# A change to a kernel

A Trainium2 kernel in raw Bass. Each change is traced through the code before it is run; then its result is given, and at the end why.

## The inputs

From the reference program:

~~~python
D_MODEL = 2048
BATCH = 1
SEQ = 512
DEPTH = 1
D_MIX = D_MODEL
NSA_HEADS = 8
NSA_KV_HEADS = 2
NSA_GROUP = NSA_HEADS // NSA_KV_HEADS
NSA_HEAD_DIM = 128
NSA_WIDTH = NSA_HEADS * NSA_HEAD_DIM
NSA_KV_WIDTH = NSA_KV_HEADS * NSA_HEAD_DIM
CMP_BLOCK = 32
CMP_STRIDE = 16
SLC_BLOCK = 64
SLC_TOP_N = 16
WINDOW = 512
SLC_QBLK = 64
WIN_QBLK = 128
RWKV_WIDTH = D_MIX - NSA_WIDTH
RWKV_HEAD_DIM = 64
RWKV_HEADS = RWKV_WIDTH // RWKV_HEAD_DIM
DECAY_LORA = 64
AAA_LORA = 64
SHIFT_COLS = 3 * RWKV_WIDTH + DECAY_LORA + AAA_LORA
NUM_BUCKETS = 32
MAX_DISTANCE = 1024
NORM_EPS = 1e-6
RWKV_GN_EPS = 64e-5
COL_Q = NSA_WIDTH
COL_KV = 6 * NSA_KV_WIDTH
COL_GATE = 3 * NSA_HEADS
COL_ZA = NSA_WIDTH
COL_ZB = RWKV_WIDTH
IN_COLS = COL_Q + COL_KV + COL_GATE + COL_ZA + SHIFT_COLS + COL_ZB
DEPTH_2 = 2
CHUNK = 64
Q_BLOCK = 128
N_MIXERS = 2
EPS = 1e-6
A_HEADS = 16
A_NOPE = 128
A_ROPE = 64
A_QK = A_NOPE + A_ROPE
A_V = 128
A_Q_LORA = 512
A_KV_LORA = 512
A_WIDTH = A_HEADS * A_V
def setup_inputs(seed=0):
    out = dict(first_inputs(seed))
    for name, value in second_inputs(seed + 1).items():
        if name != "x":
            out[name + "_2"] = value
    return out
def setup_inputs(seed=0):
    import zlib
    import numpy as np
    out = dict(_drawn_inputs(seed))
    spreads = {}
    factors = {'cmp_pos_k': 8.0,
     'rwkv_ln_b': 3.672,
     'a_norm_2': 8.0,
     'a_q_norm_2': 8.0,
     'a_kv_norm_2': 8.0,
     'a_q_gain_2': 8.0,
     'a_k_gain_2': 8.0,
     'b_norm_2': 4.89,
     'b_q_gain_2': 8.0,
     'b_k_gain_2': 8.0,
     'b_lambda_q2_2': 36.07,
     'b_lambda_k2_2': 9.693,
     'b_subln_2': 178.058,
     'b_lambda_q1_2': 2.824,
     'b_lambda_k1_2': 5.071}
    for name, (base, spread) in spreads.items():
        noise = np.random.default_rng([zlib.crc32(name.encode()), seed]).standard_normal(out[name].shape)
        drawn = base * np.exp(spread * noise) if base else spread * noise
        out[name] = __import__('jax').numpy.asarray(drawn.astype(out[name].dtype))
    for name, factor in factors.items():
        out[name] = (out[name] * factor).astype(out[name].dtype)
    return out
~~~

## The kernel

This version passes the check below. Parts that the changes do not touch are left out, as marked.

~~~python
from contextlib import ExitStack, contextmanager
import numpy as np
import concourse.bass as bass
from concourse import mybir
F32 = mybir.dt.float32
F32R = mybir.dt.float32r
I32 = mybir.dt.int32
ALU = mybir.AluOpType
ACT = mybir.ActivationFunctionType
AX = mybir.AxisListType.X
P = 128
T = 512
TB = T // P
D = 2048
KT = D // P
# ... lines 16 to 22 left out
NPAIR = RW // P
# ... lines 24 to 47 left out
    at, out = 0, {}
# ... lines 49 to 57 left out
        at, w = cols[name]
# ... lines 59 to 101 left out
        at = base
# ... lines 103 to 120 left out
class Kernel:
# ... lines 122 to 124 left out
        at = [aligned(nc)]
# ... lines 126 to 133 left out
        self.XHT, self.XLT = ([x[:, c, :] for c in range(KT)] for x in (self.XH, self.XL))
# ... lines 135 to 141 left out
        at = aligned(nc)
# ... lines 143 to 145 left out
        at = aligned(nc)
# ... lines 147 to 172 left out
    def sem(self, name):
        if self.scoped is None:
            return self.ctx.enter_context(self.nc.semaphore(name))
        self.scoped.append(self.nc.alloc_semaphore(name=name))
# ... lines 177 to 185 left out
        at, n = self.cc[name]
# ... lines 187 to 190 left out
        at, out = 0, []
# ... lines 192 to 200 left out
def param_parts(d):
# ... lines 202 to 206 left out
    for b, table in ((0, ROWS0), (1, ROWS1)):
        at = 0
        for name, n in table:
            if name in ("q_gain", "k_gain"):
                src = d[f"a_{name}_2"]
                parts = [(0, 0, src[0:1, 0:P]), (1, 0, src[0:1, P:192]), (1, 64, src[0:1, P:192])]
            elif name == "lam":
                parts = [(i, 0, d[x][0:1, :]) for i, x in enumerate(
                    ("b_lambda_q1_2", "b_lambda_k1_2", "b_lambda_q2_2", "b_lambda_k2_2"))]
            elif name in ("pos_k", "pos_v"):
                parts = [(0, 0, d["cmp_" + name][0, :, :])]
            else:
                v = d[plain[name]]
                v = v[0, :, :].rearrange("h n -> (h n)") if name == "r_k" else v[0, :]
                parts = [(0, 0, v.rearrange("(r c) -> r c", c=P))]
# ... lines 222 to 224 left out
def start(k, st, res_out):
    nc, d, B, C = k.nc, k.d, k.PSB, k.c
    _, xa, tm, dg, ra, cols = k.arena(8 * T, TB * D, 4 * T, TB * P, 2 * P, 16)
# ... lines 228 to 235 left out
    parts = param_parts(d)
# ... lines 237 to 254 left out
    with nc.Block() as block:
        @block.sync
        def _(sp):
            split = k.cc["bones"][0]
            sp.dma_start(k.C[:, 0:split], d["consts"][:, 0:split]).then_inc(small, 16)
# ... lines 260 to 268 left out
            sp.dma_start(k.C[:, split:], d["consts"][:, split:]).then_inc(c_in, 16)
# ... lines 270 to 282 left out
        def _(pe):
# ... lines 284 to 302 left out
            st.pair(pe, (0, 1), PAIR, k.XHT, k.XLT, 0, True, False, ready)
            st.pair(pe, (2, 3), PAIR, k.XHT, k.XLT, 8, False, True, ready)
            pe.wait_ge(r_in, 16 * (len(parts) - 1))
# ... lines 306 to 379 left out
class Stream:
    def __init__(self, k, tag):
# ... lines 382 to 384 left out
        self.s_high, self.s_low, self.s_used = (k.sem(f"{tag}_w_{x}") for x in ("high", "low", "used"))
# ... lines 386 to 388 left out
    def add(self, w, c0, k0, nk, width=P):
        return self.pieces(nk, [(w[k0 * P:(k0 + nk) * P, c0:c0 + width], width)])
    def pieces(self, nk, parts):
        n = len(self.units)
        self.filled[n % 4] += 16 * len(parts)
        self.units.append((parts, nk, sum(width for _, width in parts), self.filled[n % 4]))
        return n
    def used(self, eng, n):
        if n in self.by:
            self.by[n](eng)
        else:
            eng.wait_ge(self.s_used, sum(1 for m in range(n + 1) if m not in self.by))
    def shaped(self, ring, n):
        _, nk, width, _ = self.units[n]
        return ring[n % 4][:, 0:nk * width].rearrange("p (k n) -> p k n", n=width)
# ... lines 404 to 408 left out
        at = 0
# ... lines 410 to 419 left out
    def split_low(self, dve, n):
        if n >= len(self.units):
# ... lines 422 to 440 stand in the diff
        mm = self.nc.tensor.matmul
        for n in units:
            pe.wait_ge(self.s_low, n + 1)
        for c in range(nk):
            ready(k0 + c)
            for n, bank in zip(units, banks):
                wh, wl = self.shaped(self.high, n)[:, c, :], self.shaped(self.low, n)[:, c, :]
                mm(bank[:, :], wh, xh[k0 + c], start=(start and c == 0), stop=False)
                mm(bank[:, :], wh, xl[k0 + c], start=False, stop=False)
                last = mm(bank[:, :], wl, xh[k0 + c], start=False, stop=(stop and c == nk - 1))
                if c == nk - 1:
                    last.then_inc(self.s_used, 1)
    def features(self, pe, n, out, at, xh, xl, k0):
        nk = self.units[n][1]
# ... lines 455 to 457 left out
        for c in range(nk):
            wh, wl = high[:, c, at:at + P], low[:, c, at:at + P]
            mm(out, wh, xh[k0 + c], start=(c == 0), stop=False)
            mm(out, wh, xl[k0 + c], start=False, stop=False)
            last = mm(out, wl, xh[k0 + c], start=False, stop=(c == nk - 1))
        return last
    def tokens(self, pe, n, bank, blocks, xh, xl, k0, start=True, stop=True):
        _, nk, width, _ = self.units[n]
# ... lines 466 to 468 left out
        for j, tb in enumerate(blocks):
            out, t = bank[:, j * width:(j + 1) * width], slice(tb * P, (tb + 1) * P)
            for c in range(nk):
                mm(out, xh[k0 + c][:, t], high[:, c, :], start=(start and j == 0 and c == 0), stop=False)
                mm(out, xl[k0 + c][:, t], high[:, c, :], start=False, stop=False)
                last = mm(out, xh[k0 + c][:, t], low[:, c, :], start=False, stop=(stop and j == len(blocks) - 1 and c == nk - 1))
        return last
def layer1_tiles(st, w):
# ... lines 477 to 486 left out
    for h in range(NH):
        if h + 1 < NH:
            order.append(("query", Q0 + h + 1, (h + 1) * P))
        order.append(("za", ZA0 + h, c_za + h * P))
        order += feats[2 * h:2 * h + 2]
    first = len(order)
# ... lines 493 to 495 left out
        for _, _, c0 in order[0:2]:
# ... lines 497 to 500 left out
    return order, first
class Room:
    def __init__(self, k, at):
        self.at = [0, 0, at]
# ... lines 505 to 518 left out
def nsa(k, st, tiles, ntile, res_out):
    nc, d = k.nc, k.d
    B, C = k.PSB, k.c
# ... lines 522 to 532 left out
    Z, EV, S = room.tiles(2), room.tiles(2), room.tiles(3)
# ... lines 534 to 546 left out
    FBK = (6, 7)
# ... lines 548 to 551 left out
    h_mm, c_c, s_s, hb, o_mm, o_c = (k.sem("cmp_" + x) for x in ("hidden", "const", "sigmoid", "silu", "out", "copied"))
# ... lines 553 to 574 left out
    def last_unit(n):
        return max(unit_at(m) for m in range(n + 1) if unit_at(m) is not None)
    with nc.Block() as block:
        @block.sync
        def _(sp):
            extra = {}
            def later(u, f):
                extra.setdefault(u, []).append(f)
# ... lines 583 to 595 left out
            def store(t):
                sp.wait_ge(evac_d, t + 1)
                j = features.index(t) % 2
                sp.dma_start(k.PROJ[tiles[t][1], :, :], EV[:, j, :]).then_inc(ev_out[j], 16)
# ... lines 600 to 654 left out
        def _(pe):
            mm = nc.tensor.matmul
            def unit(u):
                t = u // 2
                if u % 2 == 0 and t >= 2:
                    pe.wait_ge(evac_d, t - 1)
                st.matmuls(pe, u, B[FBK[t % 2]], k.XHT, k.XLT, 8 * (u % 2), u % 2 == 0, u % 2 == 1)
# ... lines 662 to 762 left out
        def _(act):
# ... lines 764 to 769 left out
            def sigmoid(t):
                kind, c, _ = tiles[t]
                act.wait_ge(st.s_used, 2 * t + 2)
                bank = B[FBK[t % 2]]
                if kind == "gates":
                    A(TM[0:NGATE, :], bank[0:NGATE, :], ACT.Sigmoid).then_inc(a_sig, 1)
                    return
                h = c - ZA0
                if h >= 2:
                    act.wait_ge(s_out, h - 1)
                A(Z[:, h % 2, :], bank[:, :], ACT.Sigmoid).then_inc(a_sig, 1)
# ... lines 781 to 828 left out
        def _(dve):
            V = nc.vector
            TTn, STT, TS = V.tensor_tensor, V.scalar_tensor_tensor, V.tensor_scalar
            def evac(t):
                kind, c, _ = tiles[t]
                dve.wait_ge(st.s_used, 2 * t + 2)
                bank = B[FBK[t % 2]][:, :]
                if kind == "cmp":
                    out = KV[t // 2][:, t % 2, :]
                elif kind == "keys":
                    out = KK[:, (c - KS0) // 4, c % 2, :]
                elif kind == "values":
                    n = 2 * ((c - VS0) // 4) + c % 2
                    if n >= 2:
                        dve.wait_ge(v_t, n - 1)
                    out = EV[:, n % 2, :]
                elif kind == "query":
                    h = c - Q0
                    if h >= 2:
                        dve.wait_ge(s_mm, NI * (h - 1))
                    elif h == 0:
                        dve.wait_ge(h_mm, 2)
                    out = Q[:, h % 2, :]
                elif kind == "feature":
                    m = features.index(t)
                    if m >= 2:
                        dve.wait_ge(ev_out[m % 2], 16 * (m // 2))
                    else:
                        dve.wait_ge(v_t, 4)
                    out = EV[:, m % 2, :]
                else:
                    dve.wait_ge(a_sig, sigmoids.index(t) + 1)
                    if kind == "gates":
                        V.tensor_copy(TM[0:NGATE, :], TM[0:NGATE, :]).then_inc(evac_d, 1)
                    else:
                        z = Z[:, (c - ZA0) % 2, :]
                        TTn(z, bank, z, ALU.mult).then_inc(evac_d, 1)
                    return
                V.tensor_copy(out, bank).then_inc(evac_d, 1)
# ... lines 868 to 940 left out
            for t in range(SET):
                evac(t)
# ... lines 943 to 945 left out
                for f in after.get(t, ()):
# ... lines 947 to 950 left out
            for n in range(NALL):
# ... lines 952 to 955 left out
                if u is not None and n:
                    st.split_low(dve, u + 3)
                if t is not None:
                    evac(t)
# ... lines 960 to 965 left out
class Marks:
    def __init__(self, k, tag, **order):
# ... lines 968 to 970 left out
        self.next = dict.fromkeys(order, 0)
    def wait(self, eng, i, *steps):
        for s in steps if i >= 0 else ():
            e, name = s.split(".")
# ... lines 975 to 979 left out
def rwkv(k, st, tiles, first, OU):
# ... lines 981 to 1005 left out
    TT = take(2 * T).rearrange("p (h j c f) -> p h j c f", h=2, j=2, f=CH)
# ... lines 1007 to 1011 left out
    EV = room.tiles(2)
    NL = len(LEVELS)
    C, B = k.c, k.PSB
# ... lines 1015 to 1023 left out
    S = Marks(k, "rwkvs",
              pool=[f"lot{l}" for l in levels],
              pe=[f"{x}{h}{l}" for l in levels[:-1] for x in "xt" for h in halves] + ["uv"] + [f"{x}{h}{NL - 1}" for x in "xt" for h in halves] + ["pt0", "pt1", "gt", "h", "y", "q"] + [f"s{c}" for c in range(1, NCH - 1)] + ["yf"],
              act=[f"xc{h}{l}" for l in levels for h in halves] + ["uvc", "ptc0", "ptc1"],
              dve=[f"{x}{h}{l}" for l in levels[:-1] for h in halves for x in ("ta", "tb")] + [f"tb{h}{NL - 1}" for h in halves] + ["gti0", "gti1", "hb0", "hb1"] + [f"su{c}" for c in range(1, 4)] + ["qt0", "qt1"] + [f"su{c}" for c in range(4, NCH - 1)])
    E = Marks(k, "rwkvy", pe=["cen", "var", "vt"], act=["yy0", "yy", "sqy", "yc", "vsqrt", "vb", "xh"], dve=["ve", "vrec", "yn", "yb", "yz", "xl"])
# ... lines 1030 to 1032 left out
    evac_d, a_sig, o_spill, x_back = (k.sem("rwkv_" + x) for x in ("evacuated", "sigmoid", "spilled", "x_back"))
    xa_back = [k.sem(f"rwkv_xa_back{j}") for j in range(2)]
    FBK = 4
# ... lines 1036 to 1041 stand in the diff
    assert first + PRE + sum(NT) == len(tiles)
    where = {c: t for t, (_, c, _) in enumerate(tiles)}
    sigmoids = [t for t in range(first, len(tiles)) if tiles[t][0] == "zb"]
    def root_bank(i):
        return B[6] if i + 2 < NPAIR else B[7]
    def unit(i, j):
# ... lines 1048 to 1053 stand in the diff
    def blk(b):
        return slice(b * P, (b + 1) * P)
# ... lines 1056 to 1067 left out
    with nc.Block() as block:
        @block.sync
        def _(sp):
            def load(i):
                N.wait(sp, i - 1, "pe.bs", "dve.wc")
                for c0 in (R0, K0, V0):
                    if where[c0 + i] >= first:
# ... lines 1075 to 1079 left out
            def gate(i):
                E.wait(sp, i - 1, "dve.xl")
# ... lines 1082 to 1088 left out
            def store(t):
                sp.wait_ge(evac_d, t - first + 1)
                m = (t - first) % 2
                sp.dma_start(k.PROJ[tiles[t][1], :, :], EV[:, m, :]).then_inc(s_store[m], 16)
            def spill(i):
                E.wait(sp, i, "dve.xl")
                for x, buf in enumerate((SQ, Z)):
                    sp.dma_start(k.MIXD[x][NPAIR + i, :, :], buf).then_inc(o_spill, 16)
            for u in range(2 * first, 2 * (first + PRE)):
                st.load(sp, u + 4)
                if u % 2 == 0 and u > 2 * first:
                    store(u // 2 - 1)
            store(first + PRE - 1)
            for i in range(NPAIR):
                if i + 1 < NPAIR:
                    load(i + 1)
# ... lines 1105 to 1120 stand in the diff
                    back(1, 0, 4, xa_back[0])
                    S.wait(sp, i, "pe.y")
                    back(0, 4, NPAIR, xa_back[1])
                    S.wait(sp, i, "pe.s4")
                    back(1, 4, NPAIR, xa_back[1])
# ... lines 1126 to 1134 left out
            for m in range(2):
                sp.wait_ge(s_store[m], 16 * ((len(tiles) - first + 1 - m) // 2))
        @block.gpsimd
        def _(pool):
            for i in range(NPAIR):
                for l in levels:
                    if l == 1:
                        G.wait(pool, i, "act.gf0", "act.gf1")
                        S.wait(pool, i - 1, f"pe.x1{NL - 1}")
                    elif l > 2:
                        S.wait(pool, i, f"pe.x1{l - 2}")
                    S.did(nc.gpsimd.tensor_tensor(LOT[l % 2], GF, lev(l + 1), ALU.mult), "pool", f"lot{l}")
        @block.tensor
        def _(pe):
# ... lines 1149 to 1154 left out
            def crossed(cs, f):
                for c2 in cs:
                    for p, e in ((0, 0), (1, 1), (0, 1), (1, 0)):
# ... lines 1158 to 1174 stand in the diff
                    elif n == 1:
# ... lines 1176 to 1182 stand in the diff
                    pe.wait_ge(evac_d, j // 2)
                st.matmuls(pe, u, B[FBK], k.XHT, k.XLT, 8 * (u % 2), u % 2 == 0, u % 2 == 1)
# ... lines 1185 to 1209 left out
            def token_major(i, x, bank, src, ready, free):
                N.wait(pe, i, ready, free)
                for c2 in range(TB):
                    last = nc.tensor.transpose(B[bank][:, blk(c2)], src[:, blk(c2)], C("ident"))
# ... lines 1214 to 1226 left out
            def gram(i, j):
# ... lines 1228 to 1232 left out
                for c2 in (2 * j, 2 * j + 1):
                    for n in range(2):
                        last = []
                        for p, e in ((0, 0), (1, 1), (1, 0), (0, 1)):
                            c, at = 2 * c2 + p, 4 * CH * (c2 % 2) + 2 * CH * n
                            last.append(mm(B[2 + e][rows(p), at:at + 2 * CH], (SQN, LW)[n][rows(e), tok(c)], AR[rows(e), :, tok(c)], start=True, stop=True))
# ... lines 1239 to 1277 left out
            def solved(i):
# ... lines 1279 to 1312 left out
            def from_state(i):
# ... lines 1314 to 1318 left out
                S.did(last, "pe", "yf")
            def centred(i):
                E.wait(pe, i, "act.yy")
                if i + 1 < NPAIR:
                    N.wait(pe, i + 1, "dve.bon")
                else:
                    S.wait(pe, i, "act.uvc")
                    E.wait(pe, i - 1, "dve.yn")
                E.did(mm(B[7][:, :], C("cen"), Y, start=True, stop=True), "pe", "cen")
            def variances(i):
                E.wait(pe, i, "act.sqy")
                for b in range(TB):
                    last = mm(B[5][:, 2 * b:2 * b + 2], SQ[:, blk(b)], C("cmask"), start=True, stop=True)
                E.did(last, "pe", "var")
            def out_roots(i):
                E.wait(pe, i, "act.vb")
                if i + 2 < NPAIR:
                    N.wait(pe, i + 2, "dve.nmax")
                elif i + 1 < NPAIR:
                    S.wait(pe, i + 1, "act.uvc")
                E.wait(pe, i - 1, "dve.yn")
# ... lines 1340 to 1345 stand in the diff
            ahead(2)
            key_sums(0)
            ahead(3)
            key_roots(0)
            ahead(4)
# ... lines 1351 to 1353 left out
            ahead(5)
# ... lines 1355 to 1358 left out
            gram(0, 1)
            ahead(6)
# ... lines 1361 to 1377 stand in the diff
                        centred(i - 1)
                    if l == 2 and more:
                        decays(i + 1, 0)
                        decays(i + 1, 1)
                    if l == 3 and tail:
                        variances(i - 1)
# ... lines 1384 to 1395 stand in the diff
                if more:
                    values_turned(i + 1)
                state(i, 2)
# ... lines 1399 to 1405 stand in the diff
                state(i, 5)
                if more:
# ... lines 1408 to 1411 left out
                    bonus_sums(i + 1)
                from_state(i)
# ... lines 1414 to 1427 stand in the diff
            act.wait_ge(w_m, 2)
            A(TW[0:64, :], TW[0:64, :], ACT.Tanh).then_inc(w_t, 1)
# ... lines 1430 to 1438 left out
            def split(i, j):
                if unit(i, j) is not None:
                    st.split_high(act, unit(i, j) + 3)
            def sigmoid(t):
                if t is None or tiles[t][0] != "zb":
                    return
                m = t - first
                act.wait_ge(st.s_used, 2 * t + 2)
                if m >= 2:
                    act.wait_ge(s_store[m % 2], 16 * (m // 2))
                A(EV[:, m % 2, :], B[FBK][:, :], ACT.Sigmoid).then_inc(a_sig, 1)
# ... lines 1450 to 1478 left out
            def out_copy(i):
                S.wait(act, i, "pe.yf")
                E.wait(act, i - 1, "act.xh", "dve.xl")
                for p in halves:
                    E.did(A(odd(Y, p), odd(out_bank(i, p)[:, :], p), ACT.Copy), "act", ("yy0", "yy")[p])
            def out_squares(i):
                E.wait(act, i, "pe.cen")
# ... lines 1486 to 1493 left out
            def out_spread(i):
                E.wait(act, i, "dve.vrec", "pe.var")
                E.did(A(VB.rearrange("p (b e f) -> p b e f", b=TB, e=2), wide(RQ[:, 2, :, :]), ACT.Copy), "act", "vb")
            def high(i):
# ... lines 1498 to 1501 left out
                else:
                    act.wait_ge(st.s_used, NU)
                    x = k.XH[:, i + NPAIR, :]
                E.did(A(x, Y, ACT.Copy), "act", "xh")
            def ahead(j):
                st.split_high(act, 2 * first + j + 3)
            ahead(0)
            ahead(1)
            gates(0, 0)
            squares(0)
            ahead(2)
# ... lines 1513 to 1515 left out
            ahead(3)
            exps(0)
            token_major(0, V_, "V")
            ahead(4)
            token_major(0, B_, "B")
            ahead(5)
# ... lines 1522 to 1524 left out
            ahead(6)
            ahead(7)
            sigmoid(first + 3)
            for i in range(NPAIR):
                more, tail = i + 1 < NPAIR, i > 0
                for l in levels:
                    for h in halves:
                        S.wait(act, i, f"pe.x{h}{l}")
                        if l == 1:
                            S.wait(act, i - 1, f"pe.t{h}{NL - 1}")
# ... lines 1535 to 1542 stand in the diff
                        out_squares(i - 1)
# ... lines 1544 to 1550 stand in the diff
                S.wait(act, i, "pe.uv")
                S.wait(act, i - 1, "pe.pt1")
                S.did(A(TOK[:, 0, :, :], B[7][:, :].rearrange("p (c f) -> p c f", f=CH), ACT.Copy), "act", "uvc")
# ... lines 1554 to 1567 left out
                split(i, 3)
                if more:
                    token_major(i + 1, V_, "V")
                if tail:
# ... lines 1572 to 1581 stand in the diff
            out_root(i)
            out_spread(i)
# ... lines 1584 to 1587 left out
        def _(dve):
# ... lines 1589 to 1673 left out
            def second_side(i):
# ... lines 1675 to 1679 left out
                full = TT.rearrange("p h j c f -> p (h j c) f")
                G.did(TTn(full, full, eye(2 * NCH), ALU.add), "dve", "t0b")
# ... lines 1682 to 1692 left out
            def bare_states(i):
                S.wait(dve, i, "pe.h")
                S.wait(dve, i - 1, "pe.yf")
# ... lines 1696 to 1707 left out
            def out_means(i):
                E.wait(dve, i, "pe.var")
# ... lines 1710 to 1723 left out
            def low(i):
                E.wait(dve, i, "act.xh")
                hi, lo = (SQ, r32(Z)) if i < NPAIR - KEPT else (f32(k.XH[:, i + NPAIR, :]), k.XL[:, i + NPAIR, :])
                E.did(TTn(lo, Y, hi, ALU.subtract), "dve", "xl")
            def split(i, j):
                if unit(i, j) is not None:
                    st.split_low(dve, unit(i, j) + 3)
            def evac(t):
                if t is None:
                    return
                m = t - first
                dve.wait_ge(st.s_used, 2 * t + 2)
                ev, bank = EV[:, m % 2, :], B[FBK][:, :]
                if tiles[t][0] == "zb":
                    dve.wait_ge(a_sig, sigmoids.index(t) + 1)
                    TTn(ev, bank, ev, ALU.mult).then_inc(evac_d, 1)
                else:
                    if m >= 2:
                        dve.wait_ge(s_store[m % 2], 16 * (m // 2))
                    V.tensor_copy(ev, bank).then_inc(evac_d, 1)
            def ahead(j):
                st.split_low(dve, 2 * first + j + 3)
            ahead(0)
            zero(0)
            mixed(0, 0)
            evac(first)
            mixed(0, 1)
            ahead(1)
            mixed(0, 2)
            ahead(2)
            key_means(0)
            key_recip(0)
            ahead(3)
            scan(0)
            evac(first + 1)
            unit_keys(0)
# ... lines 1760 to 1768 stand in the diff
            evac(first + 2)
            put_bonus(0)
# ... lines 1771 to 1774 left out
            ahead(6)
            ahead(7)
            evac(first + 3)
            for i in range(NPAIR):
                more, tail = i + 1 < NPAIR, i > 0
                for l in levels:
# ... lines 1781 to 1783 left out
                    if more and l == 5:
                        key_means(i + 1)
# ... lines 1786 to 1797 stand in the diff
                        out_means(i - 1)
                if tail:
# ... lines 1800 to 1827 left out
                    queries(i + 1)
                state(i, 5)
# ... lines 1830 to 1836 stand in the diff
                    grams(i + 1, 1)
                    second_side(i + 1)
# ... lines 1839 to 1841 left out
                if not more:
                    split(i, 3)
# ... lines 1844 to 1915 left out
def mixed_out(k, st, OU, angles):
# ... lines 1917 to 1919 left out
    OUTB = out_banks(k)
    W0 = OU[0, 0]
# ... lines 1922 to 1925 left out
    def ahead(n):
        a = OU[n - 1, 1] + 4 if n else W0 + 6
        return range(a, OU[n, 1] + 4)
    with nc.Block() as block:
        @block.sync
        def _(sp):
            angles.load(sp)
            sp.dma_start(k.RES[:, :, :], k.RESD.rearrange("c p t -> p c t")).then_inc(x_in, 16)
            for u in range(W0 + 8, OU[KT - 1, 1] + 5):
# ... lines 1935 to 1937 left out
        def _(pe):
            for n in range(KT):
                if n >= 4:
                    pe.wait_ge(m_evac, n - 3)
                    st.matmuls(pe, OU[n, 0], OUTB[n % 4], k.XHT, k.XLT, 0, True, False)
                st.matmuls(pe, OU[n, 1], OUTB[n % 4], k.XHT, k.XLT, 8, False, True)
# ... lines 1944 to 1956 left out
        def _(act):
            for n in range(KT):
                for u in ahead(n):
# ... lines 1960 to 1971 left out
            st.split_high(act, OU[KT - 1, 1] + 4)
# ... lines 1973 to 1982 left out
        def _(dve):
            nc.vector.memset(EPSC, EPS).then_inc(m_eps, 1)
            for n in range(KT):
# ... lines 1986 to 1988 left out
                nc.vector.tensor_copy(Y[:, n, :], OUTB[n % 4][:, :]).then_inc(m_evac, 1)
# ... lines 1990 to 2007 left out
def latent_units(st, w, wq, wkv, w_out):
    KU, QRU, QNU, VU, OU, AU = {}, {}, {}, {}, {}, {}
# ... lines 2010 to 2014 left out
        OU[n, h] = st.add(w_out, n * P, 8 * (1 - h), 8)
# ... lines 2016 to 2040 left out
def latent(k, st, units, res_out):
    nc, d = k.nc, k.d
    B, C = k.PSB, k.c
# ... lines 2044 to 2084 left out
    AU, KU, QRU, QNU, VU, OU = units
# ... lines 2086 to 2097 left out
        st.by[KU[i]] = lambda eng, i=i: N.wait(eng, i, "pe.k1")
        st.by[QRU[i]] = lambda eng, i=i: N.wait(eng, i, "pe.qr")
        st.by[QNU[i]] = lambda eng, i=i: N.wait(eng, i, "pe.qn1")
        st.by[VU[i]] = lambda eng, i=i: V_.wait(eng, i, "pe.b")
# ... lines 2102 to 2126 left out
    with nc.Block() as block:
        @block.sync
        def _(sp):
# ... lines 2130 to 2151 left out
            def residual(n):
                if n >= 6:
                    sp.wait_ge(rt_out[n % 6], 16 * (n // 6))
                    sp.wait_ge(o_lo, n - 5)
                elif n == 2:
                    S.wait(sp, NP - 1, "dve.b31")
                sp.dma_start(RT[n % 6], k.RESD[n, :, :]).then_inc(rt_in[n % 6], 16)
            def store(n):
                sp.wait_ge(o_evac, n + 1)
                sp.dma_start(k.RESD[n, :, :], RT[n % 6]).then_inc(rt_out[n % 6], 16)
# ... lines 2162 to 2325 left out
            def tile(t):
                if t >= 4:
                    pe.wait_ge(a_evac, t - 3 if t < 6 else t - 1)
                for h in halves:
                    st.matmuls(pe, AU[t, h], bank_of(t), k.XHT, k.XLT, 8 * h, h == 0, h == 1)
# ... lines 2331 to 2402 left out
        def _(act):
# ... lines 2404 to 2415 left out
            def key_high(i, e):
                N.wait(act, i, f"dve.kg{e}")
                S.wait(act, i - 1, "pe.s3")
# ... lines 2419 to 2431 left out
            def rotary_key_high(i):
                N.wait(act, i, "dve.kr1")
                S.wait(act, i - 1, "pe.s3")
                N.did(A(KRH, KRF, ACT.Copy), "act", "krh")
            def rotary_high(i):
                W.wait(act, i, "dve.qa")
                S.wait(act, i - 1, "pe.s3")
# ... lines 2439 to 2480 left out
            def sigmoid(t):
                g = t - KPE_TILE - 1
                act.wait_ge(a_evac, t + 1)
                if g >= 2:
                    act.wait_ge(a_gate, g - 1)
                A(SG[g % 2], GT[:, g % 2, :], ACT.Sigmoid).then_inc(a_sig, 1)
# ... lines 2487 to 2494 left out
            def square_and_high(n):
                act.wait_ge(h_add, n + 1)
                A(k.XHT[n], k.RES[:, n, :], ACT.Copy, scale=k.prm("a_norm", n)).then_inc(h_hi, 1)
# ... lines 2498 to 2578 left out
        def _(pool):
            Pt = nc.gpsimd.tensor_tensor
            for i in range(NP):
                for e in heads:
                    N.wait(pool, i, f"act.kh{e}")
                    S.wait(pool, i - 1, "pe.s3")
# ... lines 2585 to 2597 left out
        def _(dve):
# ... lines 2599 to 2606 left out
            def query_copy(i, e):
                N.wait(dve, i, f"pe.qn{e}")
                S.wait(dve, i - 1, "pe.s3")
# ... lines 2610 to 2687 left out
            def out_evac(n):
                st.used(dve, OU[n, 0])
# ... lines 2690 to 2694 left out
            def evac(t):
                g = t - KPE_TILE - 1
                st.used(dve, AU[t, 1])
                if g >= 2:
                    dve.wait_ge(ev_out[g % 2], 16 * (g // 2))
                out = RAW[:, t, :] if g < -1 else KPR if g < 0 else GT[:, g % 2, :]
                TTn(out, bank_of(t)[:, :], RSA, ALU.mult).then_inc(a_evac, 1)
# ... lines 2702 to 2705 left out
            def residual(n):
                STT(out=Y[:, n, :], in0=Y[:, n, :], scalar=k.prm("post_g", n), in1=OB[:, :], op0=ALU.mult, op1=ALU.mult).then_inc(h_y, 1)
            def residual_add(n):
                dve.wait_ge(h_y, n + 1)
                TTn(k.RES[:, n, :], k.RES[:, n, :], Y[:, n, :], ALU.add).then_inc(h_add, 1)
            def residual_low(n):
                dve.wait_ge(h_hi, n + 1)
                STT(out=k.XLT[n], in0=k.RES[:, n, :], scalar=k.prm("a_norm", n), in1=f32(k.XHT[n]), op0=ALU.mult, op1=ALU.subtract).then_inc(h_lo, 1)
# ... lines 2714 to 2745 left out
            after = {6: [lambda: normed(0)], 7: [lambda: split_behind(0)], 10: [lambda: normed(1), rotary_key_gain], 11: [lambda: split_behind(1)], 12: [rotary_key],
                     13: [lambda: key_copy(0, 0), lambda: key_copy(0, 1), lambda: st.split_low(dve, KU[0] + 3)], 14: [lambda: key_means(0), lambda: key_diagonals(0)],
                     15: [lambda: keys(0), lambda: st.split_low(dve, QRU[0] + 3), lambda: rotary_gain(0), lambda: query_copy(0, 0), lambda: st.split_low(dve, QNU[0] + 3)],
# ... lines 2749 to 2764 stand in the diff
            st.split_low(dve, AU[3, 0])
            row_norm()
            dve.wait_ge(res_out, 64)
            for t in range(2, AT):
                for h in halves:
                    st.split_low(dve, AU[t, h] + 3)
                if t == 2:
                    evac(0)
                    evac(1)
                if t > KPE_TILE + 1:
                    gated(t - 1)
                evac(t)
                for f in after.get(t, ()):
# ... lines 2778 to 2824 left out
            for n in range(KT):
                for u in range(last, OU[n, 0] + 4):
                    st.split_low(dve, u)
                last = max(last, OU[n, 0] + 4)
# ... lines 2829 to 2848 left out
def layer3(k, st, units, carry):
    nc, d = k.nc, k.d
    B, C = k.PSB, k.c
# ... lines 2852 to 2854 left out
    U0, OU = units
# ... lines 2856 to 2859 left out
    o.append(0)
# ... lines 2861 to 2900 left out
    v_bias, v_max, v_nmax, v_rec, v_pa, v_prob, v_evac, v_rqr, v_rqx, v_dg, v_key, v_osr, v_o, v_oz, v_lo, v_lam, v_gate, v_rs = (s("d_dve_" + x) for x in (
        "biased", "max", "scaled_max", "recips", "first", "probs", "evacuated", "q_recip", "q_factor", "diag", "keys", "out_recip", "out", "out_gated", "out_low", "lambda", "gated", "norm"))
    a_kroot, a_exp, a_pt, a_sq, a_root, a_rs, a_sig, a_os, a_oroot, a_hi, a_lam, a_oc = (s("d_act_" + x) for x in (
        "key_roots", "exps", "pt", "squares", "roots", "norm", "sigmoid", "out_squares", "out_root", "out_high", "lambda", "out_copied"))
# ... lines 2905 to 2927 left out
    with nc.Block() as block:
        @block.sync
        def _(sp):
# ... lines 2931 to 2953 left out
            def store(n):
                sp.wait_ge(a_oc, n + 1)
                sp.dma_start(d["out"][0, :, n * P:(n + 1) * P].rearrange("(b p) c -> p b c", p=P), OC[n % 2]).then_inc(o_done[n % 2], 16)
# ... lines 2957 to 2972 left out
        def _(pe):
            mm = nc.tensor.matmul
            def tile(p, i):
                t = 8 * p + i
                if t >= 2:
                    pe.wait_ge(v_evac, t - 1)
                for h in HALF if t else (1,):
                    st.matmuls(pe, U0 + 2 * t + h, FB[t % 2], XH, XL, 8 * h, h == 0, h == 1)
# ... lines 2981 to 3046 left out
            def value_unit(p, u):
# ... lines 3048 to 3053 left out
                if u < 3:
                    last.then_inc(st.s_used, 1)
# ... lines 3056 to 3167 left out
        def _(act):
# ... lines 3169 to 3217 left out
            def sigmoid(p, j):
                act.wait_ge(v_evac, evacs(p, 6 + j))
                if p:
                    act.wait_ge(v_gate, 2 * p + j - 1)
                Ac(SG[:, j, :], Z[p % 2][:, j, :], ACT.Sigmoid).then_inc(a_sig, 1)
# ... lines 3223 to 3338 left out
        def _(dve):
# ... lines 3340 to 3378 left out
            def evac(p, i):
                c = i % 2
                if i in (4, 5):
                    dve.wait_ge(p_v, 2 * p + c + 1)
                    if p >= 2:
                        dve.wait_ge(p_values, 2 * (p - 1))
                    high, low = (v[p % 2][c] for v in (VTH, VTL))
                    for j in HALF:
                        b = 2 * c + j
                        TS(high[:, j, :], FB[c][:, 2 * P * j:2 * P * j + 2 * P], RC[:, b:b + 1], None, ALU.mult).then_inc(v_vhi, 1)
                    for j in HALF:
                        b = 2 * c + j
                        dve.wait_ge(v_vhi, 4 * p + b + 1)
                        last = STT(out=low[:, j, :], in0=FB[c][:, 2 * P * j:2 * P * j + 2 * P], scalar=RC[:, b:b + 1], in1=f32(high[:, j, :]), op0=ALU.mult, op1=ALU.subtract)
                    last.then_inc(v_evac, 1)
                    return
                st.used(dve, U0 + 2 * (8 * p + i) + 1)
                if i < 4:
                    if p:
                        dve.wait_ge((v_qlo, v_klo)[i // 2], 2 * p)
                    out = (QF, KF)[i // 2][:, c, :]
                else:
                    out = Z[p % 2][:, c, :]
                TTn(out, FB[c][:, :], RB, ALU.mult).then_inc(v_evac, 1)
# ... lines 3403 to 3585 left out
def layers(k, dram, stop):
    st = Stream(k, "w")
    tiles, first = layer1_tiles(st, dram["w_in"][0, :, :])
# ... lines 3589 to 3611 left out
def kernel(**inputs):
# ... lines 3613 to 3618 left out
    dram = {n: nc.dram_tensor(n, a.shape, mybir.dt.from_np(a.dtype), kind="ExternalInput").ap() for n, a in arrays.items()}
    dram["out"] = nc.dram_tensor("out", (1, T, D), F32, kind="ExternalOutput").ap()
# ... lines 3621 to 3623 left out
~~~

## The check

Each version is built for the chip and then run in the instruction-level simulator with its race detector on. The run must end, and the outputs must be finite and agree with the reference within bounds. A version can fail by a data race, a semaphore race, a deadlock, NaN or inf, wrong values, a read of memory that it has not written, or a refusal by the build. The simulator fills memory that was never written with NaN and refuses most reads of bytes that still belong to an earlier tile.

## Change 1, to the kernel above

~~~diff
--- before.py
+++ after.py
@@ -422,19 +422,19 @@
             return
         dve.wait_ge(self.s_high, n + 1)
         self.nc.vector.tensor_tensor(self.shaped(self.low, n), self.shaped(self.raw, n), f32(self.shaped(self.high, n)), ALU.subtract).then_inc(self.s_low, 1)
-    def matmuls(self, pe, n, bank, xh, xl, k0, start, stop, part=None):
+    def matmuls(self, pe, n, bank, xh, xl, k0, start, stop, part=None, parts=2):
         _, nk, width, _ = self.units[n]
-        if part != 1:
+        if part in (None, 0):
             pe.wait_ge(self.s_low, n + 1)
         mm = self.nc.tensor.matmul
         out = bank[0:width, :]
         high, low = self.shaped(self.high, n), self.shaped(self.low, n)
-        for c in range(nk) if part is None else range(nk // 2 * part, nk // 2 * part + nk // 2):
+        for c in range(nk) if part is None else range(nk // parts * part, nk // parts * (part + 1)):
             wh, wl = high[:, c, :], low[:, c, :]
             mm(out, wh, xh[k0 + c], start=(start and c == 0), stop=False)
             mm(out, wh, xl[k0 + c], start=False, stop=False)
             last = mm(out, wl, xh[k0 + c], start=False, stop=(stop and c == nk - 1))
-        if part != 0:
+        if part in (None, parts - 1):
             last.then_inc(self.s_used, 1)
     def pair(self, pe, units, banks, xh, xl, k0, start, stop, ready):
         nk = self.units[units[0]][1]
@@ -1036,6 +1036,7 @@
     KEPT = 3
     NT = [2, 2, 2, 2, 2, 2, 1, 0]
     PRE = 4
+    SPLITS = [{1: 0, 2: 1, 4: 2} if n == 2 else {1: 0, 4: 1} for n in NT]
     NU = 2 * len(tiles)
     W0 = NU
     OUTB = out_banks(k)
@@ -1048,6 +1049,10 @@
         return 2 * (first + PRE + sum(NT[:i])) + j if j < 2 * NT[i] else None
     def tile(i, j):
         return first + PRE + sum(NT[:i]) + j if j < NT[i] else None
+    def early(i):
+        return tile(i, 0) if NT[i] == 2 else None
+    def late(i):
+        return tile(i, NT[i] - 1) if NT[i] else None
     def stored(eng, t):
         m = t - first
         eng.wait_ge(s_store[m % 2], 16 * (m // 2) + 16)
@@ -1105,16 +1110,16 @@
                 for j in range(4):
                     if unit(i, j) is not None:
                         st.load(sp, unit(i, j) + 4)
-                    if j == 0 and i and tile(i - 1, 1) is not None:
-                        store(tile(i - 1, 1))
+                    if j == 0 and i and late(i - 1) is not None:
+                        store(late(i - 1))
                     if j == 1 and 2 <= i < NPAIR - KEPT + 2:
                         spill(i - 2)
-                    if j == 2 and tile(i, 0) is not None:
-                        store(tile(i, 0))
+                    if j == 2 and early(i) is not None:
+                        store(early(i))
                     if j == 3 and i:
                         gate(i - 1)
                 if i == NPAIR - 2:
-                    sp.wait_ge(st.s_used, NU)
+                    sp.wait_ge(st.s_used, NU - 1)
                     sp.wait_ge(o_spill, 32 * (NPAIR - KEPT))
                     back(0, 0, 4, xa_back[0])
                     S.wait(sp, i, "pe.pt1")
@@ -1158,17 +1163,17 @@
                         last = f(c2, e, p)
                 return last
             def piece(i, j):
-                u = unit(i, j // 2)
+                u = unit(i, j // 4)
                 if u is None:
                     return
                 t = u // 2
-                if u % 2 == 0 and j % 2 == 0 and t > first:
+                if u % 2 == 0 and j % 4 == 0 and t > first:
                     pe.wait_ge(evac_d, t - first)
-                st.matmuls(pe, u, B[FBK], k.XHT, k.XLT, 8 * (u % 2), u % 2 == 0, u % 2 == 1, j % 2)
-            def out_half(n, part):
+                st.matmuls(pe, u, B[FBK], k.XHT, k.XLT, 8 * (u % 2), u % 2 == 0, u % 2 == 1, j % 4, 4)
+            def out_piece(n, part):
                 i = NPAIR - 1
-                if n == 0:
-                    pe.wait_ge(xa_back[part], 32)
+                if n == 0 and part % 2 == 0:
+                    pe.wait_ge(xa_back[part // 2], 32)
                 if part == 0:
                     if n == 0:
                         pe.wait_ge(evac_d, len(tiles) - first)
@@ -1176,7 +1181,13 @@
                         E.wait(pe, i - 1, "act.yy")
                     else:
                         S.wait(pe, i, "dve.qt1")
-                st.matmuls(pe, OU[n, 0], OUTB[n], k.XHT, k.XLT, 0, True, False, part)
+                st.matmuls(pe, OU[n, 0], OUTB[n], k.XHT, k.XLT, 0, True, False, part, 4)
+            def fill(i, at):
+                for j in PIECES[i].get(at, ()):
+                    if i + 1 < NPAIR:
+                        piece(i, j)
+                    else:
+                        out_piece(j // 4, j % 4)
             def ahead(j):
                 u = 2 * first + j
                 if j % 2 == 0 and j:
@@ -1340,6 +1351,11 @@
                 for b in range(TB):
                     last = nc.tensor.transpose(root_bank(i)[:, blk(b)], VB[:, blk(b)], C("ident"))
                 E.did(last, "pe", "vt")
+            full = {"start": (0, 1, 2, 3), "x2": (4, 5), "x3": (6, 7), "x4": (8, 9), "x5": (10, 11), "solved": (12, 13), "s3": (14, 15)}
+            PIECES = [dict(full) for _ in range(NPAIR - 2)]
+            PIECES[0].update(start=(), x1=(0, 1, 2, 3))
+            PIECES.append({"start": (0, 1, 2), "t3": (3,), "t4": (4,), "t5": (5,), "solved": (6, 7)})
+            PIECES.append({"start": (0, 1, 2), "t2": (3,), "t4": (4,), "t5": (5,), "solved": (6,), "s3": (7,), "yf": (8,), "cen": (9, 10), "var": (11, 12), "roots": (13, 14, 15)})
             ahead(1)
             decays(0, 0)
             decays(0, 1)
@@ -1361,17 +1377,12 @@
             ahead(7)
             for i in range(NPAIR):
                 more, tail = i + 1 < NPAIR, i > 0
-                piece(i, 0)
-                piece(i, 1)
-                if not more:
-                    out_half(0, 0)
+                fill(i, "start")
                 for l in levels:
                     products(i, l)
-                    if l > 1:
-                        piece(i, l)
-                    if not more and l in (2, 4):
-                        out_half(l // 2 - 1, 2 - l // 2)
+                    fill(i, f"x{l}")
                     sums(i, l)
+                    fill(i, f"t{l}")
                     if l == 4:
                         value_scores(i)
                     if l == 1 and tail:
@@ -1384,12 +1395,13 @@
                     if l == 4 and more:
                         key_sums(i + 1)
                 solved(i)
-                piece(i, 6)
+                fill(i, "solved")
                 if more:
                     key_roots(i + 1)
                 if tail:
                     out_roots(i - 1)
                 increments(i)
+                fill(i, "h")
                 outputs(i)
                 queries_solved(i)
                 state(i, 1)
@@ -1399,7 +1411,7 @@
                 if more:
                     bs_turned(i + 1)
                 state(i, 3)
-                piece(i, 7)
+                fill(i, "s3")
                 state(i, 4)
                 if more:
                     ks_turned(i + 1)
@@ -1414,14 +1426,14 @@
                 if more:
                     lower(i + 1)
                     gram(i + 1, 1)
-            out_half(1, 1)
-            centred(NPAIR - 1)
-            out_half(2, 0)
-            variances(NPAIR - 1)
-            out_half(2, 1)
-            out_roots(NPAIR - 1)
-            for part in range(2):
-                out_half(3, part)
+            i = NPAIR - 1
+            fill(i, "yf")
+            centred(i)
+            fill(i, "cen")
+            variances(i)
+            fill(i, "var")
+            out_roots(i)
+            fill(i, "roots")
         @block.scalar
         def _(act):
             A = nc.scalar.activation
@@ -1535,8 +1547,8 @@
                         S.did(A(X[:, HC * h:HC * h + HC, :], B[h][:, 0:HC * CH].rearrange("p (c f) -> p c f", f=CH), ACT.Copy), "act", f"xc{h}{l}")
                     if l == 1 and tail:
                         out_copy(i - 1)
-                    if l in (1, 2, 4):
-                        split(i, l // 2)
+                    if l in SPLITS[i]:
+                        split(i, SPLITS[i][l])
                     if l == 2 and not more:
                         st.split_high(act, W0 + 3)
                     if l == 2 and tail:
@@ -1544,7 +1556,7 @@
                     if l == 3 and more:
                         gates(i + 1, 0)
                     if l == 3:
-                        sigmoid(tile(i, 0))
+                        sigmoid(early(i))
                     if l == 4 and more:
                         squares(i + 1)
                         gates(i + 1, 1)
@@ -1572,10 +1584,11 @@
                     high(i - 1)
                 if more:
                     token_major(i + 1, B_, "B")
+                sigmoid(late(i))
+                if more:
                     token_major(i + 1, K_, "K")
                     token_major(i + 1, A_, "A")
                     turned_lower(i + 1)
-                sigmoid(tile(i, 1))
             i = NPAIR - 1
             out_copy(i)
             out_squares(i)
@@ -1760,9 +1773,9 @@
             rates(0)
             decayed_rates(0)
             scaled_keys(0)
-            ahead(4)
             decayed_keys(0)
             removals(0)
+            ahead(4)
             ahead(5)
             queries(0)
             bonus(0)
@@ -1786,12 +1799,12 @@
                     level(i, 1, l)
                     if l == 1 and tail:
                         split(i - 1, 3)
-                    if l in (1, 2, 4):
-                        split(i, l // 2)
+                    if l in SPLITS[i]:
+                        split(i, SPLITS[i][l])
                     if l == 2 and not more:
                         st.split_low(dve, W0 + 3)
                     if l == 3:
-                        evac(tile(i, 0))
+                        evac(early(i))
                     if more and l in (2, 3, 4):
                         mixed(i + 1, l - 2)
                     if tail and l == 4:
@@ -1830,7 +1843,7 @@
                 if more:
                     bonus(i + 1)
                 state(i, 6)
-                evac(tile(i, 1))
+                evac(late(i))
                 if more:
                     grams(i + 1, 0)
                     first_level(i + 1)
@@ -2749,16 +2762,14 @@
                      16: [lambda: rotary_turn(0), lambda: query_copy(0, 1)], 17: [lambda: query_factors(0)]}
             TTn(GK, k.prm("k_gain", 0), k.prm("q_gain", 0), ALU.mult).then_inc(gk, 1)
             residual(0)
+            residual_add(0)
             residual(1)
-            residual_add(0)
-            residual(2)
             residual_add(1)
             for n in range(KT):
-                if n + 3 < KT:
-                    residual(n + 3)
+                residual_low(n)
                 if n + 2 < KT:
+                    residual(n + 2)
                     residual_add(n + 2)
-                residual_low(n)
                 if n == 13:
                     for h in halves:
                         st.split_low(dve, AU[2, h])
~~~

### Trace

1. Diff in order.
 - `matmuls`: new `parts=2`; `s_low` wait at part None/0, `s_used` increment at None/`parts - 1`.
 - rwkv constants: `SPLITS`, `early`, `late`.
 - SP: stores use `late(i - 1)` and `early(i)`; `s_used` wait NU becomes NU - 1 before `back`.
 - PE: `piece` and `out_piece` by quarters, `fill`, `PIECES`, regrouped loop and tail (banks B[4], OUTB[0..3]).
 - ACT: splits by `SPLITS`, `sigmoid(early)` at l=3, `sigmoid(late)` before `K_`.
 - DVE: `ahead(4)` after `removals(0)`; splits; `evac(early/late)`.
 - latent DVE: residual order (`h_y`, `h_add`, `h_hi`, `h_lo`).

2. Quarter ranges. With nk=8 and parts=4, `range(nk // parts * part, nk // parts * (part + 1))` gives 0-1, 2-3, 4-5, 6-7. `start` fires at c=0, `stop` at c=7. The `last.then_inc(self.s_used, 1)` occurs once, at part 3. With the default parts=2, part 0 waits and part 1 increments as before.

3. Coverage of `PIECES`. NPAIR is 8 and the existing pieces 2..5 and 6 fix levels as 1..5. Pairs 1..5 issue 0-3 at start, 4-7 at x2/x3, 8-11 at x4/x5, 12-13 at solved, 14-15 at s3: four units. Pair 0 moves 0-3 to x1. Pair 6 issues 0,1,2,t3,t4,t5 and two at solved: 8 pieces, two units, agreeing with NT[6]=1. Pair 7 issues 0..15 in order through yf, cen, var, roots. No piece is skipped or repeated, and `fill(i, "h")` is empty.

4. B[4] reuse. Does a new tile's start overwrite an unread one? `if u % 2 == 0 and j % 4 == 0 and t > first: pe.wait_ge(evac_d, t - first)` covers each tile. Pair 0, tile first+4: evac_d 4, supplied by the prologue `evac(first + 3)`. Pair 3: tile(3,1) starts at x4 and needs `evac(early(3))`, done by DVE at l=3 after x3's unit. Pair 6's tile waits for `evac(late(5))`. All evacuations precede the need, without a cycle.

5. Ring of four. `split(i, j)` fills slot of unit(i,j)+3, last used by unit(i,j)-1. For pair 3: l=1 needs unit(2,3), finished at s3 of pair 2; l=2 needs unit(3,0), finished at start; l=4 needs unit(3,1), finished at x3. In pair 0, unit(0,0) ends at x1, before ACT's l=2. For pair 6 units are NU-2 and NU-1. The l=1 split fills W0+1; the l=4 split fills W0+2 and needs NU-2, finished at t3, before products(4). That explains moving it from l=2: with piece 3 at t3 the old place would have stalled ACT before xc3. DVE order is W0 (`split(i - 1, 3)`), W0+1, W0+2, and W0+3 at pair 7's l=2. The split order stays increasing.

6. Tile 16 (pair 6). `early(6)` is None, `late(6)` is tile(6,0). Its last unit ends at solved; ACT `sigmoid(late)` waits `s_used` and DVE evacuates after `state(i, 6)`. For m=16 the `s_store[0]` wait is 128: stores m=0,2,...,14 are eight times 16. SP stores it at i=7, j=0. Could `gate(5)` at i=6, j=3 need it? That would block SP. It is the last tile and could not be for `load(7)`, which already ran before its old store; a late zb fits, with gate(6) and gate(7) following the new store. The exact column order is left out.

7. ACT order near `sigmoid(late(i))`. It waits for unit(i,3), ended on PE at s3. ACT then does `token_major(i + 1, K_, "K")`, whose PE transpose `ks_turned` follows state 4. So nothing ACT now delays can be required before s3 through that path; `bs_turned`, which feeds the `B_` copy, stands before s3. No cycle appears.

8. `sp.wait_ge(st.s_used, NU - 1)`. Only unit NU-1 may still run; it is odd, so k0=8 and it reads XH/XL 8..15. The printed `back` calls cover 0..4 and 4..NPAIR, that is 0..7. Would the later reload of chunks 8..12 (left-out lines) race with NU-1? Before it SP passes `S.wait(sp, i, "pe.s4")` for i=6. On PE, pieces 6 and 7 are at solved, before s4, and the Trainium skill's TensorE page states that MATMULs start and complete in program order. So s4 implies NU-1 is done. ACT's `high(5)` separately waits `act.wait_ge(st.s_used, NU)`, and pair 6's solved pieces need nothing behind it.

9. Pair 7 start. `if n == 0 and part % 2 == 0: pe.wait_ge(xa_back[part // 2], 32)` makes part 2 wait for chunks 4..7 now at start, not at l=2. The DMAs feeding `xa_back[1]` wait on pe.y and pe.s4 of pair 6, all earlier on PE. Parts 0-1 read 0..3, parts 2-3 read 4..7, so each is covered; no deadlock. evac_d for all tiles needs `evac(late(6))`, at the end of pair 6 on DVE.

10. OUTB banks. n=1 opens at t4, later than before, still after `E.wait(pe, i - 1, "act.yy")`. n=2 part 0 moves from after `centred(7)` to "yf", so it loses centred's wait on act.yy of pair 7. Is OUTB[2] the bank that `out_copy(7)` reads? `out_banks` and `out_bank` are left out. The printed guard for n≥2 is `S.wait(pe, i, "dve.qt1")`, naming the query-solve copy as the bank's last reader; the y bank is a different live result, written before q and finished at yf. OUTB must also avoid B[7] and B[5], which cen and var use. Nothing printed makes the two equal. n=3 part 0 now precedes `out_roots(7)`, but follows `variances`, hence act.sqy, and has the same guard.

11. DVE prologue. `ahead(4)` makes low of 2first+7, needed by PE `ahead(7)` and by SP's load of 2first+11. `decayed_keys(0)` and `removals(0)` feed gram work issued before PE `ahead(6)`; no printed line makes them wait on either. It closes as far as shown.

12. Latent residuals. Order: 0, add 0, 1, add 1, then low(n), residual(n+2), add(n+2). `residual_add` waits `h_y` n+1, needed since DVE's drain does not make same-engine read-after-write safe on the VectorE page; the wait is present. low(n) waits h_hi n+1, for which ACT needs h_add n+1: add(n) always precedes it. At n=13, add(15) precedes the AU[2] split as before; n=14 and 15 only do low. All 16 of each occur.

13. Weighing. Counters, ring slots and evacuation order close. The riskiest access is n=2's first piece before `centred(7)`, closed by the `dve.qt1` wait unless an unseen bank map shares it with the output. Next is the looser NU - 1 wait, closed by pe.s4 and the chunk halves. The forecast is a pass, with a data race the main alternative.

Verdict before the run: it passes the check (chance of passing: 80 in 100).

### Result

The version passed the check. It also gave the right result on a Trainium2 chip.

## Why change 1 passed

A near version deadlocked:

~~~text
DeadlockException: Deadlock detected!
simulate(): machine quiescent with 8 timeline(s) still parked — deadlock:
  Core 0: PE waits for ACT, ACT waits for PE.
  Core 0: PE is stuck at I-11285 (EventSemaphore, just before kernel.py:1206): rwkvy_act (Sem119) is 37 and must be >= 39. ACT I-13037 (Activation, kernel.py:1500) would add 1, but comes 2 instructions after I-13033, where ACT is stuck; 18 more instructions would add to it.
  Core 0: ACT is stuck at I-13033 (Activation, kernel.py:419): w_w_used (Sem106) is 122 and must be >= 123. PE I-11348 (Matmult, kernel.py:436) would add 1, but comes 59 instructions after I-11285, where PE is stuck; 267 more instructions would add to it.
[cut]
~~~

From that version to this one:

~~~diff
--- before.py
+++ after.py
@@ -1037,4 +1037,5 @@
     NT = [2, 2, 2, 2, 2, 2, 1, 0]
     PRE = 4
+    SPLITS = [{1: 0, 2: 1, 4: 2} if n == 2 else {1: 0, 4: 1} for n in NT]
     NU = 2 * len(tiles)
     W0 = NU
@@ -1547,6 +1548,6 @@
                     if l == 1 and tail:
                         out_copy(i - 1)
-                    if l in (1, 2, 4):
-                        split(i, l // 2)
+                    if l in SPLITS[i]:
+                        split(i, SPLITS[i][l])
                     if l == 2 and not more:
                         st.split_high(act, W0 + 3)
@@ -1799,6 +1800,6 @@
                     if l == 1 and tail:
                         split(i - 1, 3)
-                    if l in (1, 2, 4):
-                        split(i, l // 2)
+                    if l in SPLITS[i]:
+                        split(i, SPLITS[i][l])
                     if l == 2 and not more:
                         st.split_low(dve, W0 + 3)
~~~

The tightest place is the weight split in pair 6, the only pair with `NT` equal to 1. `split(6, 1)` refills the ring slot of unit NU-2, so it waits until that unit is used. PE now spreads that unit over `"start": (0, 1, 2), "t3": (3,)`, and only the last piece increments `s_used`.

In the near version ACT called this split at l == 2, before `out_squares(i - 1)`. It stuck with `w_w_used` 122, needing 123. That makes NU-1 equal to 123, and the missing increment is unit 122's last matmul. PE stuck with `rwkvy_act` at 37, needing 39. With seven ACT marks per pair, 37 is pair 5's `yy` and 39 its `yc`, which likely comes from the `out_squares(5)` behind the blocked split. The PE wait itself is in lines left out; it likely belongs to `decays(7, 1)`, ahead of t3.

`{1: 0, 4: 1}` moves the split to l == 4. ACT reaches it after `pe.x` of level 4, which PE issues after piece 3 at t3, so no cycle remains. The deciding rule comes from the code: a wait must not stand before work that the awaited increment needs. The message confirms it.

The trace in hindsight. The forecast was right. Step 5 decided it: it placed unit NU-2's end at t3 and the new split at l=4. It called the old place a stall of "ACT before xc3". That holds, but the message shows the cycle closing earlier, on pair 5's `yc`; the step did not follow the stall to a deadlock. Step 6 left the tile order open, step 10 the bank map and step 11 the gram waits. All three rested partly on lines left out; the simulator run found no fault there, and the chip gave the right result. The last step named the third output bank as riskiest, while the near run points to the split order.

To carry over. When a matmul's completion increment is moved later by cutting it into pieces, check every in-order engine that waits on it: nothing queued behind that wait may be needed before the last piece is issued. Check separately the iteration with a different unit count.
